# A change to a kernel

A Trainium2 kernel in raw Bass. Each change is traced through the code before it is run; then its result is given, and at the end why.

## The inputs

From the reference program:

~~~python
D_MODEL = 1024
BATCH = 1
SEQ = 1024
DEPTH = 1
DEC_BATCH = 8
DEC_SEQ = 16
PAST_LEN = 512
CHUNK = 64
N_META = 16
HEAD_DIM = 64
FOX_HEADS = 8
SWA_HEADS = 8
SWA_KV_HEADS = 2
WINDOW = 128
WINDOW_CHUNKS = WINDOW // CHUNK
SWA_BUF = min(WINDOW, PAST_LEN)
D_FF = 4 * D_MODEL
ROPE_THETA = 10000.0
Q_BLOCK = 128
EPS = 1e-6
FORGET_BIAS_INIT = 3.0
FOX_W = FOX_HEADS * HEAD_DIM
SWA_QW = SWA_HEADS * HEAD_DIM
SWA_KVW = SWA_KV_HEADS * HEAD_DIM
IN_SIZES = (FOX_W, FOX_W, FOX_W, FOX_HEADS, SWA_QW, SWA_KVW, SWA_KVW, D_MODEL, D_MODEL)
D_IN = sum(IN_SIZES)
kernel_name = "fox_swa_sink_meta_streaming_encoder_step"
_drawn_inputs = setup_inputs
def setup_inputs(seed: int = 0) -> dict:
    key = jax.random.key(seed)
    ks = jax.random.split(key, 20)
    nrm = lambda k, shape, scale: jax.random.normal(k, shape, jnp.float32) * scale
    return {
        'x_prompt': nrm(ks[0], (BATCH, SEQ, D_MODEL), 1.0),
        'x_sample': nrm(ks[1], (DEC_BATCH, DEC_SEQ, D_MODEL), 1.0),
        'cache_fox_k': nrm(ks[2], (DEPTH, DEC_BATCH, PAST_LEN, FOX_HEADS, HEAD_DIM), 1.0),
        'cache_fox_v': nrm(ks[3], (DEPTH, DEC_BATCH, PAST_LEN, FOX_HEADS, HEAD_DIM), 1.0),
        'cache_fox_logf': jax.nn.log_sigmoid(FORGET_BIAS_INIT + nrm(ks[4], (DEPTH, DEC_BATCH, PAST_LEN, FOX_HEADS), 1.0)),
        'cache_swa_k': nrm(ks[5], (DEPTH, DEC_BATCH, SWA_BUF, SWA_KV_HEADS, HEAD_DIM), 1.0),
        'cache_swa_v': nrm(ks[6], (DEPTH, DEC_BATCH, SWA_BUF, SWA_KV_HEADS, HEAD_DIM), 1.0),
        'meta_tokens': nrm(ks[7], (N_META, D_MODEL), 1.0),
        'w_in': nrm(ks[8], (DEPTH, D_MODEL, D_IN), D_MODEL ** -0.5),
        'b_forget': FORGET_BIAS_INIT + nrm(ks[9], (DEPTH, FOX_HEADS), 0.1),
        'attn_sinks': nrm(ks[10], (DEPTH, SWA_HEADS), 0.5),
        'w_o_fox': nrm(ks[11], (DEPTH, FOX_W, D_MODEL), FOX_W ** -0.5),
        'w_o_swa': nrm(ks[12], (DEPTH, SWA_QW, D_MODEL), SWA_QW ** -0.5),
        'w_out': nrm(ks[13], (DEPTH, D_MODEL, D_MODEL), D_MODEL ** -0.5),
        'g_pre_mix': 1.0 + nrm(ks[14], (DEPTH, D_MODEL), 0.05),
        'g_post_mix': 1.0 + nrm(ks[15], (DEPTH, D_MODEL), 0.05),
        'g_pre_mlp': 1.0 + nrm(ks[16], (DEPTH, D_MODEL), 0.05),
        'g_post_mlp': 1.0 + nrm(ks[17], (DEPTH, D_MODEL), 0.05),
        'w_up': nrm(ks[18], (DEPTH, D_MODEL, D_FF), D_MODEL ** -0.5),
        'w_down': nrm(ks[19], (DEPTH, D_FF, D_MODEL), D_FF ** -0.5),
    }
def setup_inputs(seed=0):
    import zlib
    import numpy as np
    out = dict(_drawn_inputs(seed))
    spreads = {}
    factors = {'attn_sinks': 8.0}
    for name, (base, spread) in spreads.items():
        noise = np.random.default_rng([zlib.crc32(name.encode()), seed]).standard_normal(out[name].shape)
        drawn = base * np.exp(spread * noise) if base else spread * noise
        out[name] = __import__('jax').numpy.asarray(drawn.astype(out[name].dtype))
    for name, factor in factors.items():
        out[name] = (out[name] * factor).astype(out[name].dtype)
    return out
~~~

## The kernel

This version passes the check below. Parts that the changes do not touch are left out, as marked.

~~~python
from contextlib import ExitStack
import concourse.bass as bass
from concourse import mybir
P = 128
F32 = mybir.dt.float32
F32R = mybir.dt.float32r
ALU = mybir.AluOpType
ACT = mybir.ActivationFunctionType
AX_X = mybir.AxisListType.X
D = 1024
KT = D // P
META, SEQ, STREAMS, NEW = 16, 1024, 8, 16
PAST, SBUF_WIN = 512, 128
PK = PAST + 16
# ... lines 15 to 19 left out
HEADS, DH = 8, 64
# ... lines 21 to 46 left out
ITEMS = 64
GROUPS = ITEMS // 2
STEPS = ITEMS + 3
KVB = [0] + [META + P * j for j in range(8)] + [S0]
# ... lines 51 to 61 left out
def fox_w(i):
    return META + P * (i + 1)
def fox_chunks(i):
    w = fox_w(i)
# ... lines 66 to 91 left out
FOX_CH = [sum(len(fox_chunks(m % 8)) for m in range(n)) for n in range(ITEMS + 1)]
SWA_CB = FOX_CH[ITEMS]
SAM_CB = SWA_CB + ITEMS
NORM_R = 20
TURN, V_ROUND, K_ROUND, HI = {}, {}, {}, {}
def number_rounds():
    r, hi = NORM_R, 0
    for s in range(STEPS):
        p, t = divmod(s, 16)
        if 0 <= s - 2 < ITEMS:
            TURN[s - 2] = []
            for _ in four_by_four((s - 2) % 8 + 2):
                TURN[s - 2].append(r)
                hi += 1
                HI[r] = hi
                r += 1
        if p < 4 and t in (2, 3, 4):
            V_ROUND.setdefault(p, []).append(r)
            hi += 3 if t == 2 else 2
            HI[r] = hi
            r += 1
        if p < 4 and t in (5, 6, 7):
            K_ROUND.setdefault(p, []).append(r)
# ... lines 115 to 120 stand in the diff
assert SAM_RB % 2 == 0 and SAM_CB % 2 == 0 and SWA_PRE % 2 == 0
ROUND_AT, ROUND_USED = {}, [0, 0, 0]
for r_ in range(SAM_RB):
    s_ = r_ % 2 if r_ < NORM_R else (r_ - NORM_R) % 3
    ROUND_AT[r_] = s_, ROUND_USED[s_]
    ROUND_USED[s_] += 1
def two_banks(n):
    return isinstance(n, int) and 4 <= n < U_SAM
# ... lines 129 to 131 left out
        self.slot = b % 2
        self.nth = b // 2 + (per // 2) * it if per else b // 2
def layer(nc, I, O, scratch):
    o_scr, sig_scr, h_scr = scratch
    keep = ExitStack()
    with keep:
        def sb(name, shape, dt=F32, ctx=keep):
            return ctx.enter_context(nc.sbuf_tensor(name, shape, dt))
        def sem(name):
            return keep.enter_context(nc.semaphore(name))
        gb = [keep.enter_context(nc.psum_tensor(f"gb{c}", [P, 512], F32)) for c in range(3)]
        sc = [keep.enter_context(nc.psum_tensor(f"sc{c}", [P, 512], F32)) for c in range(2)]
        tp = [keep.enter_context(nc.psum_tensor(f"tp{c}", [P, 512], F32)) for c in range(2)]
        po = keep.enter_context(nc.psum_tensor("po", [P, 512], F32))
        rbank = [tp[0], tp[1], gb[2]]
# ... lines 147 to 149 left out
        raw = [sb(f"raw{s}", [P, 1024]) for s in range(2)]
        wh = [sb(f"wh{s}", [P, 1024], F32R) for s in range(2)]
# ... lines 152 to 174 left out
        tm = sb("tm", [P, 10 * P], ctx=F1)
# ... lines 176 to 287 left out
        wr[0] = wr_first + [raw[x][:, 512 * h:512 * h + 512] for x in range(2) for h in range(2)] + wr_late
# ... lines 289 to 317 left out
        yg = raw
        td = [[[wh[0][:, :], wh[1][:, :]], [wl[0][:, :], wl[1][:, :]]],
# ... lines 320 to 325 left out
        fbank = [po, gb[2], po]
        Xh3 = Xh[:, :].rearrange("p (k n) -> p k n", k=KT)
        Xl3 = Xl[:, :].rearrange("p (k n) -> p k n", k=KT)
        Mh3 = Mh[:, :].rearrange("p (k n) -> p k n", k=KT)
        Ml3 = Ml[:, :].rearrange("p (k n) -> p k n", k=KT)
        Oh3 = Oh[:, :].rearrange("p (k n) -> p k n", k=KT)
        Ol3 = Ol[:, :].rearrange("p (k n) -> p k n", k=KT)
        raw_full = [sem(f"raw_full{s}") for s in range(2)]
        w_hi, w_lo, w_half = sem("w_hi"), sem("w_lo"), sem("w_half")
        gemm_done = sem("gemm_done")
        bank_free = [sem(f"bank_free{c}") for c in range(3)]
        tp_full = sem("tp_full")
        tp_free = [sem(f"tp_free{s}") for s in range(3)]
        tp_hi = sem("tp_hi")
        sc_full, sc_free = sem("sc_full"), sem("sc_free")
        cst_in, cst_r, id_in, gpre_in = sem("cst_in"), sem("cst_r"), sem("id_in"), sem("gpre_in")
        x_in = [sem(f"x_in{t}") for t in range(10)]
# ... lines 343 to 350 left out
        q_hi, q_lo, k_hi, k_lo, vs_done = sem("q_hi"), sem("q_lo"), sem("k_hi"), sem("k_lo"), sem("vs_done")
        kv_out, tab_in = sem("kv_out"), sem("tab_in")
# ... lines 353 to 394 left out
        def load(sp, U, parts):
            if not isinstance(U.n, int) or U.n >= 2:
                sp.wait_ge(w_lo, U.n - 1)
            dst = raw[U.slot][:, :].rearrange("p (k n) -> p k n", k=KT)
            for part, src in parts:
                sp.dma_start(part(dst), src).then_inc(raw_full[U.slot], 16)
        def hi(act, U, used=None):
            act.wait_ge(raw_full[U.slot], U.nth * 32 + 32)
            if not isinstance(U.n, int) or U.n >= 2:
                act.wait_ge(gemm_done, U.n * 3 - 3 if used is None else used)
            nc.scalar.activation(wh[U.slot][:, :], raw[U.slot][:, :], ACT.Copy).then_inc(w_hi, 1)
        def hi_half(act, U, x):
            if x == 0:
                act.wait_ge(raw_full[U.slot], U.nth * 32 + 32)
                act.wait_ge(gemm_done, U.n * 3 - 3)
            nc.scalar.activation(wh[U.slot][:, 512 * x:512 * x + 512], raw[U.slot][:, 512 * x:512 * x + 512],
                                 ACT.Copy).then_inc((w_half, w_hi)[x], 1)
        def lo(pool, U):
            pool.wait_ge(w_hi, U.n + 1)
            for x in range(4):
                q = slice(256 * x, 256 * x + 256)
                last = nc.gpsimd.tensor_tensor(wl[U.slot][:, q], raw[U.slot][:, q], wh[U.slot][:, q].bitcast(F32),
                                               ALU.subtract)
            last.then_inc(w_lo, 1)
        def bank_at(U, c):
            return (U.n + c + 1) % 2 if two_banks(U.n) else c
        def bank_wait(pe, U, c):
            if not two_banks(U.n):
                if not isinstance(U.n, int) or U.n > 0:
# ... lines 424 to 429 left out
        def gemm(pe, U, c, cols, between=()):
            if c == 0:
                pe.wait_ge(w_lo, U.n + 1)
# ... lines 433 to 435 left out
            for k in range(KT):
                ws = slice(k * P, (k + 1) * P)
                for j, (w_, x_) in enumerate(((wh, Xh3), (wl, Xh3), (wh, Xl3))):
# ... lines 439 to 447 left out
        def at(eng, x):
            return x if isinstance(x, int) else eng.snap(eng.to_reg(x))
        def gemm_wait(eng, U, c):
            eng.wait_ge(gemm_done, first_done(U.n, c) if isinstance(U.n, int) and U.n < 2 else U.n * 3 + (c + 1))
# ... lines 452 to 475 left out
        def norm_act(act):
# ... lines 477 to 504 left out
            hi(act, Unit(1))
# ... lines 506 to 522 left out
        def f_hi_act(act):
            act.wait_ge(raw_full[0], 32)
            act.wait_ge(f_zero, 1)
            nc.scalar.activation(fw3[:, :, 0:8], raw[0][:, :].rearrange("p (k n) -> p k n", k=KT)[:, :, 0:8],
                                 ACT.Copy).then_inc(w_hi, 1)
        def f_lo_pool(pool):
            pool.wait_ge(w_hi, 1)
            nc.gpsimd.tensor_tensor(fw3[:, :, 32:40], raw[0][:, :].rearrange("p (k n) -> p k n", k=KT)[:, :, 0:8],
                                    fw3[:, :, 0:8].bitcast(F32), ALU.subtract).then_inc(w_lo, 1)
        def hi_second(act):
            act.wait_ge(raw_full[0], 64)
            nc.scalar.activation(wh[0][:, :], raw[0][:, :], ACT.Copy).then_inc(w_hi, 1)
# ... lines 535 to 550 left out
        def norm_dve(v):
# ... lines 552 to 564 left out
            def low(s):
                n, c0 = XROWS[s], XCOL[s]
                for h in range(2):
                    v.wait_ge(x_hi, 2 * s + h + 1)
                    nc.vector.tensor_tensor(Xl3[:, 4 * h:4 * h + 4, c0:c0 + n], four(x_bank(s, h))[:, :, 0:n],
                                            Xh3[:, 4 * h:4 * h + 4, c0:c0 + n].bitcast(F32),
                                            ALU.subtract).then_inc(tp_free[h], 1)
# ... lines 572 to 606 left out
        def norm_pe(pe):
            pe.wait_ge(id_in, 16)
            def turn(t):
                n = XROWS[t]
                pe.wait_ge(xs_done, t + 1)
                for h in range(2):
                    if t >= 2:
                        pe.wait_ge(tp_free[h], t - 1)
# ... lines 615 to 619 left out
            def gates(c, between=()):
                a, b = CHUNK_ALL[c]
                if c == 0:
                    pe.wait_ge(w_lo, 1)
# ... lines 624 to 632 left out
            def first(c, between=()):
                a, b = CHUNK_ALL[c]
                if c == 0:
                    pe.wait_ge(w_lo, 2)
                if c == 2:
                    pe.wait_ge(bank_free[1], 1)
                for k in range(KT):
                    ws = slice(k * P, (k + 1) * P)
                    for j, (w_, x_) in enumerate(((wh, Xh3), (wl, Xh3), (wh, Xl3))):
# ... lines 642 to 657 left out
            for c in range(3):
                for h in range(2):
                    pe.wait_ge(tp_free[h], 3 * c + 4)
                gates(c, [lambda t=t: turn(t) for t in turns[c][0]])
                first(c, [lambda t=t: turn(t) for t in turns[c][1]])
        class Count:
            def __init__(self, b, per=0, it=0):
                self.slot = b % 2
                self.n = b + per * it if per else b
                self.half = b // 2 + (per // 2) * it if per else b // 2
        class Round:
            def __init__(self, b, per=0, it=0):
                self.n = b + per * it if per else b
                if b < SAM_RB:
                    self.slot, self.half = ROUND_AT[b]
                else:
                    self.slot, half = b % 2, ROUND_USED[b % 2] + (b - SAM_RB) // 2
                    self.half = half + (per // 2) * it if per else half
        def later(base, d):
            return Count(base[0] + d, base[1], base[2])
        def positive(x):
            return not isinstance(x, int) or x > 0
        def round_fill(pe, R, blocks, n=P, m=P):
            if R.slot == 2 and R.half == 0:
# ... lines 682 to 687 stand in the diff
        def round_read(eng, R):
            eng.wait_ge(tp_free[R.slot], R.half + 1)
        def rounds_read(eng, Rs):
            last = [(R.slot, at(eng, R.half + 1)) for R in list({R.slot: R for R in Rs}.values())]
            apart(eng)
            for slot, n in last:
                eng.wait_ge(tp_free[slot], n)
        def chunk_slot(pe, C):
            if positive(C.n) and not (isinstance(C.n, int) and C.n < 2):
                pe.wait_ge(sc_free, C.n - 1)
            return sc[C.slot]
        def part(t, reg, size, c0=0):
            if isinstance(reg, int):
# ... lines 701 to 736 left out
        def lf_act_(act):
# ... lines 738 to 742 left out
            hi(act, Unit(3))
# ... lines 744 to 755 left out
        def tables_load(sp):
            sp.wait_ge(sc_free, FOX_CH[ITEMS])
            sp.wait_ge(kv_out, 4 * 96)
# ... lines 759 to 789 left out
        def fill_pe(pe, fill, units, s, a, b):
            first = sum(fill[:s])
            for n in range(first + a, first + b):
# ... lines 793 to 795 left out
                if c == 0 and k == 0:
                    pe.wait_ge(w_lo, m + 1)
# ... lines 798 to 801 left out
                nc.tensor.matmul(bank[:, 0:x1 - x0], wh[U.slot][:, ws], Xh3[:, k, x0:x1], start=(k == 0), stop=False)
                nc.tensor.matmul(bank[:, 0:x1 - x0], wl[U.slot][:, ws], Xh3[:, k, x0:x1], start=False, stop=False)
                last = nc.tensor.matmul(bank[:, 0:x1 - x0], wh[U.slot][:, ws], Xl3[:, k, x0:x1],
# ... lines 805 to 828 left out
        def v_keep(v, m, c, p):
            a, b = CHUNK_ALL[c]
            if c == 0 and p >= 1:
                v.wait_ge(v_kept, p)
                v.wait_ge(tp_full, V_ROUND[p - 1][-1] + 1)
# ... lines 834 to 848 left out
        def gate_store(sp, U, g):
# ... lines 850 to 853 left out
            dst = sig_scr[g * P:g * P + P, :] if isinstance(g, int) else sig_scr[bass.ds(g * P, P), :]
# ... lines 855 to 923 left out
        Vs4 = Vs[:, :].rearrange("p (h b x) -> p h b x", h=2, b=9)
# ... lines 925 to 950 left out
        def fox_bias(H, i, j):
# ... lines 952 to 956 left out
            n, first = fox_edge(i), ckb[H % 2][:, a:b]
            return bass.AP(first.tensor, first.offset,
                           [first.ap[0], [2 * KEYS + BIAS_AT[i] - KEYS * (H % 2) - a, 2], [1, n]])
# ... lines 960 to 963 left out
        def fox_edge_pool(pool, n):
            H, i = fox_at(n)
            w, x = fox_w(i), fox_edge(i)
# ... lines 967 to 988 left out
        def fox_exp_act(act, n):
            us, m = u[n % 2][:, 0:fox_w(n % 8)], 3 * (n % 4) + len(fox_chunks(n % 8)) - 1
# ... lines 991 to 993 left out
        def inv_dve(v, n):
            v.wait_ge(p_done, n + 1)
            nc.vector.reciprocal(rinv[:, n % 4:n % 4 + 1], ssum[:, n % 4:n % 4 + 1]).then_inc(sum_inv, 1)
        def scale_act(act, n, w):
            us = u[n % 2][:, 0:w]
            act.wait_ge(sum_inv, n + 1)
            nc.scalar.activation(us, us, ACT.Copy, scale=rinv[:, n % 4:n % 4 + 1]).then_inc(p_scaled, 1)
        def fox_turn_pe(pe, n, j):
# ... lines 1002 to 1004 left out
            round_fill(pe, Round(TURN[n][j]), [u[n % 2][:, KVB[m]:KVB[m] + P] for m in range(a, b)])
        def fox_turned_act(act, n, j):
# ... lines 1007 to 1013 left out
            R = Round(TURN[n][j])
            act.wait_ge(tp_full, R.n + 1)
            nc.scalar.activation(PTh3[:, a:b, x:x + P], four(rbank[R.slot])[:, 0:b - a, :], ACT.Copy).then_inc(tp_hi, 1)
        def fox_turned_dve(v, n, j):
            a, b = four_by_four(n % 8 + 2)[j]
            x = P * (n % 2)
            R = Round(TURN[n][j])
            v.wait_ge(tp_hi, HI[R.n])
            y = 1 if j == 0 else 0
            if y:
                nc.vector.tensor_tensor(PTh3[32:32 + META, 0, x:x + P], rbank[R.slot][0:META, 0:P],
                                        PTh3[0:META, 0, x:x + P].bitcast(F32), ALU.subtract).then_inc(meta_lo, 1)
            nc.vector.tensor_tensor(PTl3[:, a + y:b, x:x + P], four(rbank[R.slot])[:, y:b - a, :],
                                    PTh3[:, a + y:b, x:x + P].bitcast(F32), ALU.subtract).then_inc(tp_free[R.slot], 1)
        def fox_values_pe(pe, G):
            H, e = G // 4, G % 4
            rounds_read(pe, [Round(r) for n in (2 * G, 2 * G + 1) for r in TURN[n]])
            if G % 8 < 4:
                rounds_read(pe, [Round(V_ROUND[G // 8][(2 * e + 2) // 4])])
# ... lines 1033 to 1037 left out
            nc.tensor.matmul(po[:, o:o + 2 * P], Vs4[:, H % 2, 0, :], PTh3[:, 0, :], start=True, stop=False)
            for j in range(1, 2 * e + 3):
                x = P if j == 2 * e + 2 else 0
                vs = Vs4[:, H % 2, j, :]
# ... lines 1042 to 1060 left out
        def v_round_pe(pe, p, r):
            if r == 0:
                unit_kept(pe, u_v(p))
            round_fill(pe, Round(V_ROUND[p][r]), [nC[:, c:c + P] for c in KVB[4 * r:4 * r + 4]])
        def k_round_pe(pe, p, r):
            if r == 0:
                unit_kept(pe, u_k(p))
            round_fill(pe, Round(K_ROUND[p][r]), [nB[:, c:c + P] for c in KVB[4 * r:4 * r + 4]])
        def v_round_act(act, p, r):
            R, b = Round(V_ROUND[p][r]), min(4 * r + 4, 9)
            if r == 0 and p >= 1:
                act.wait_ge(pv_done, 8 * p)
                act.wait_ge(kv_out, 96 * p)
            act.wait_ge(tp_full, R.n + 1)
            y = 1 if r == 0 else 0
            if y:
                act.wait_ge(vm_zero, 1)
                nc.scalar.activation(Vs4[0:META, :, 0:1, 0:DH], heads_of(rbank[R.slot], 0, 1)[0:META], ACT.Copy).then_inc(tp_hi, 1)
            nc.scalar.activation(Vs4[:, :, 4 * r + y:b, 0:DH], heads_of(rbank[R.slot], y, b - 4 * r), ACT.Copy).then_inc(tp_hi, 1)
            w = P * len(KVB[4 * r:4 * r + 4])
# ... lines 1081 to 1087 stand in the diff
            nc.vector.tensor_tensor(Vs4[:, :, 4 * r + y:b, DH:P], heads_of(rbank[R.slot], y, b - 4 * r),
                                    Vs4[:, :, 4 * r + y:b, 0:DH].bitcast(F32), ALU.subtract).then_inc(tp_free[R.slot], 1)
        def meta_values_dve(v, R, n):
            nc.vector.tensor_tensor(Vs4[0:META, :, 0:1, DH:P], heads_of(rbank[R.slot], 0, 1)[0:META],
                                    Vs4[0:META, :, 0:1, 0:DH].bitcast(F32), ALU.subtract).then_inc(vs_done, 1)
            v.wait_ge(vs_done, n + 1)
            nc.vector.tensor_copy(Vs4[32:32 + META, :, 0:1, :], Vs4[0:META, :, 0:1, :]).then_inc(vs_done, 1)
        def meta_zero_dve(v):
            nc.vector.memset(Vs4[:, :, 0:1, :].bitcast(F32), 0.0).then_inc(vm_zero, 1)
        def k_round_act(act, p, r):
            R = Round(K_ROUND[p][r])
            if r == 0:
                act.wait_ge(kv_out, 96 * p + 48)
            act.wait_ge(tp_full, R.n + 1)
            w = P * len(KVB[4 * r:4 * r + 4])
            nc.scalar.activation(tm[:, 512 * r:512 * r + w], rbank[R.slot][:, 0:w], ACT.Copy).then_inc(tp_free[R.slot], 1)
        def kv_store(sp, p, rounds, p_out, s_out):
            rounds_read(sp, [Round(r) for r in rounds])
            full = part(O[p_out][META:KEYS, :], p, P).rearrange("(j t) n -> t j n", t=P)
            sp.dma_start(full, tm[:, P:9 * P].rearrange("t (j n) -> t j n", j=8)).then_inc(kv_out, 16)
            sp.dma_start(part(O[p_out][0:META, :], p, P), tm[0:META, 0:P]).then_inc(kv_out, 16)
            sp.dma_start(part(O[s_out], p, P), tm[:, 9 * P:10 * P]).then_inc(kv_out, 16)
        def fox_pe(pe):
            for s in range(STEPS):
# ... lines 1112 to 1114 left out
                turns = len(TURN[n]) if 0 <= n < ITEMS else 0
# ... lines 1116 to 1119 left out
                if s % 8 == 7 and s < ITEMS:
                    at_ = 2
                if s < ITEMS:
# ... lines 1123 to 1132 left out
                    v_round_pe(pe, p, t - 2)
                fill_pe(pe, FOX_FILL, FOX_FILL_UNITS, s, at_, fill)
                if p < 4 and t in (5, 6, 7):
                    k_round_pe(pe, p, t - 5)
        def fox_act(act):
# ... lines 1138 to 1144 stand in the diff
                if 0 <= n < ITEMS:
                    for j in range(len(TURN[n])):
                        fox_turned_act(act, n, j)
                for m, c in FOX_ENDS[s - 1] if s else ():
                    if m == U_KB:
                        rope_act(act, Unit(m), c, c, 1.0)
                for m, x in FOX_HI[s]:
                    hi_half(act, Unit(m), x)
                if s < ITEMS:
# ... lines 1154 to 1159 stand in the diff
                    k_round_act(act, p, t - 5)
                if s % 4 in (1, 2) and (s + 3) // 4 < 16:
                    q_split_act(act, (s + 3) // 4, s % 4 - 1)
                for m, c in FOX_ENDS[s]:
                    if m in GATES:
                        gate_act(act, Unit(m), c, GATES.index(m))
                    elif m in (u_q(1), u_q(2), u_q(3)):
                        q_keep(act, m, c, (m - 1) // 3)
                    if c == 2:
                        if m == U_KB:
                            rope_act(act, Unit(m), c, c, 1.0)
                        if s >= 60:
                            hi(act, Unit(m + 2))
        def rope_k_dve(v, c):
            if c == 0:
                v.wait_ge(tab_in, 32)
                v.wait_ge(kv_out, 4 * 96)
            rope_dve(v, Unit(U_KB), c, c, 1.0, kbT)
        def fox_kept_dve(v, m, c):
            if m in (u_v(1), u_v(2), u_v(3)):
# ... lines 1180 to 1182 left out
        def fox_dve(v):
            for s in range(STEPS):
                p, t = divmod(s, 16)
                n = s - 2
                early = 1 if 0 <= n < ITEMS and len(TURN[n]) == 3 else 0
                if early:
                    fox_turned_dve(v, n, 0)
                if s < ITEMS:
                    fox_max_dve(v, s)
                if 0 <= n < ITEMS:
                    for j in range(early, len(TURN[n])):
                        fox_turned_dve(v, n, j)
                for m, c in FOX_ENDS[s - 1] if s else ():
                    if m == U_KB:
                        rope_k_dve(v, c)
# ... lines 1198 to 1203 stand in the diff
                    q_split_dve(v, M)
                if s % 8 == 5 and (s + 3) // 8 < 8:
# ... lines 1206 to 1212 stand in the diff
                for m, c in FOX_ENDS[s]:
                    if m == U_KB and c == 2:
                        rope_k_dve(v, c)
                    elif s % 8 != 6:
# ... lines 1217 to 1220 left out
        def fox_pool(pool):
            for s in range(STEPS):
                p, t = divmod(s, 16)
                if 4 <= s + 2 < ITEMS:
# ... lines 1225 to 1240 left out
                    fox_keep_pool(pool, p + 1, u_v(p + 1), v_kept, vTs, nC, 1.0)
        def fox_sp(sp):
            for s in range(STEPS):
                p, t = divmod(s, 16)
# ... lines 1245 to 1250 stand in the diff
                if s >= 11 and s % 8 == 3:
                    fox_store_o(sp, s // 8 - 1)
                for m, c in FOX_ENDS[s]:
                    if c == 2:
# ... lines 1255 to 1271 left out
        def pre_round_pe(pe, j):
            if j is None:
                return
            R = Round(SWA_PRE + j)
# ... lines 1276 to 1283 left out
            pe.wait_ge(tp_free[R.slot], R.half)
            pe.wait_ge(cst_in, 96)
            for n, c0 in enumerate(LFB):
                last = nc.tensor.transpose(rbank[R.slot][:, 8 * n:8 * n + 8], lfq[:, c0:c0 + P], ident[0:8, 0:8])
            last.then_inc(tp_full, 1)
        def pre_pe(pe):
            for c in range(3):
                gemm(pe, Unit(U_VB), c, CHUNK_ALL[c])
            rounds = ((None, 0), (1, None, 2), (3,))
            for c in range(3):
                gemm(pe, Unit(U_QB0), c, CHUNK_ALL[c], [lambda j=j: pre_round_pe(pe, j) for j in rounds[c]])
# ... lines 1295 to 1299 left out
        def pre_act(act):
# ... lines 1301 to 1305 left out
            hi(act, Unit(U_VB + 2))
# ... lines 1307 to 1315 left out
            hi(act, Unit(U_QB0 + 2))
            R = Round(SWA_PRE + 3)
            act.wait_ge(tp_full, R.n + 1)
            nc.scalar.activation(lfT[:, :], rbank[R.slot][:, 0:80], ACT.Copy).then_inc(tp_free[R.slot], 1)
        def pre_round_act(act, j):
            R = Round(SWA_PRE + j)
            act.wait_ge(tp_full, R.n + 1)
            if j == 0:
                nc.scalar.activation(Vs4[0:META, :, 0:1, 0:DH], heads_of(rbank[R.slot], 0, 1)[0:META], ACT.Copy).then_inc(tp_hi, 1)
            a, b = (1, 4) if j == 0 else (0, 4) if j == 1 else (0, 1)
            nc.scalar.activation(Vs4[:, :, 4 * j + a:4 * j + b, 0:DH], heads_of(rbank[R.slot], a, b), ACT.Copy).then_inc(tp_hi, 1)
            if j == 2:
                nc.scalar.activation(vball[:, :], rbank[R.slot][:, :], ACT.Copy).then_inc(tp_hi, 1)
# ... lines 1329 to 1348 left out
        def pre_round_dve(v, j):
            R = Round(SWA_PRE + j)
            v.wait_ge(tp_hi, HI_PRE + (2, 3, 5)[j])
# ... lines 1352 to 1354 left out
            nc.vector.tensor_tensor(Vs4[:, :, 4 * j + a:4 * j + b, DH:P], heads_of(rbank[R.slot], a, b),
                                    Vs4[:, :, 4 * j + a:4 * j + b, 0:DH].bitcast(F32), ALU.subtract).then_inc(tp_free[R.slot], 1)
# ... lines 1357 to 1367 left out
        def pre_sp(sp):
            load(sp, Unit(U_VB + 4), parts_of(U_VB + 4))
            for j in range(4):
                round_read(sp, Round(SWA_PRE + j))
# ... lines 1372 to 1413 left out
        def swa_max_dve(v, n):
# ... lines 1415 to 1420 left out
            if n >= 2:
                v.wait_ge(p_done, ITEMS + n - 1)
# ... lines 1423 to 1426 left out
        def swa_sinks_pool(pool, u_, h):
            n = 16 * u_ + h
            if n >= 2:
                pool.wait_ge(p_done, ITEMS + n - 1)
# ... lines 1431 to 1443 left out
        def swa_scale_dve(v, n):
            ps = es[n % 2][:, 0:swa_width(n % 16 // 2)]
            v.wait_ge(sum_inv, ITEMS + n + 1)
# ... lines 1447 to 1449 left out
        def swa_turn_pe(pe, n):
            pe.wait_ge(p_scaled, ITEMS + n + 1)
            round_fill(pe, Round(SWA_RB + n), [es[n % 2][:, c:c + P] for c in swa_slices(n % 16 // 2)])
# ... lines 1453 to 1455 left out
        def swa_turned_act(act, n):
            a, b, x = swa_place(n)
            R = Round(SWA_RB + n)
# ... lines 1459 to 1461 left out
            nc.scalar.activation(PTh3[:, a:b, x:x + P], four(rbank[R.slot])[:, 0:b - a, :], ACT.Copy).then_inc(tp_hi, 1)
        def swa_turned_dve(v, n):
            a, b, x = swa_place(n)
            R = Round(SWA_RB + n)
            v.wait_ge(tp_hi, HI_SWA + n + 1)
            nc.vector.tensor_tensor(PTh3[32:32 + META, a, x:x + P], rbank[R.slot][0:META, 0:P],
                                    PTh3[0:META, a, x:x + P].bitcast(F32), ALU.subtract).then_inc(meta_lo, 1)
            c = 2 * (n // 2 % 3)
            nc.vector.tensor_tensor(PTl3[:, c:c + b - a - 1, x:x + P], four(rbank[R.slot])[:, 1:b - a, :],
                                    PTh3[:, a + 1:b, x:x + P].bitcast(F32), ALU.subtract).then_inc(tp_free[R.slot], 1)
        def swa_values_pe(pe, G):
            u_, i = G // 8, G % 8
            rounds_read(pe, [Round(SWA_RB + 2 * G), Round(SWA_RB + 2 * G + 1)])
            if G == 0:
                pe.wait_ge(vs_done, 10)
                rounds_read(pe, [Round(SWA_PRE + 1), Round(SWA_PRE + 2)])
            pe.wait_ge(meta_lo, ITEMS + 2 * G + 2)
# ... lines 1479 to 1481 left out
            nc.tensor.matmul(po[:, o:o + 2 * P], Vs4[:, u_ // 2, 0, :], PTh3[:, b0, :], start=True, stop=False)
            for t, blk in enumerate(blocks):
                vs = Vs4[:, u_ // 2, blk, :]
# ... lines 1485 to 1512 left out
        def swa_pe(pe):
            for s in range(STEPS):
                if 0 <= s - 2 < ITEMS:
                    swa_turn_pe(pe, s - 2)
                if s < ITEMS:
# ... lines 1518 to 1525 left out
        def swa_act(act):
            for s in range(STEPS):
# ... lines 1528 to 1531 left out
                if 0 <= s - 2 < ITEMS:
# ... lines 1533 to 1536 left out
                if s < ITEMS:
# ... lines 1538 to 1549 left out
        def swa_dve(v):
            for s in range(STEPS):
                if 0 <= s - 1 < ITEMS:
                    inv_dve(v, ITEMS + s - 1)
                    swa_scale_dve(v, s - 1)
                if s < ITEMS:
# ... lines 1556 to 1559 left out
                if 0 <= s - 2 < ITEMS:
# ... lines 1561 to 1581 left out
        def swa_pool(pool):
            for s in range(STEPS):
                if 1 <= s < ITEMS - 1 and (s + 1) % 16 < 2:
# ... lines 1585 to 1619 left out
        class Sam:
# ... lines 1621 to 1625 left out
            def round(self, d):
                return Round(SAM_RB + SAM_ROUNDS * self.e + d, 2 * SAM_ROUNDS, self.it)
# ... lines 1628 to 1643 left out
        def sam_sp(sp, it):
            for e in range(2):
                S = Sam(it, e)
                last = isinstance(it, int)
# ... lines 1648 to 1731 left out
        def sam_rest_pe(pe, S, following):
                e, U = S.e, S.U
                def turn_f():
                    R = S.round(4)
                    pe.wait_ge(tp_free[R.slot], R.half)
                    for t in range(4):
                        last = nc.tensor.transpose(rbank[R.slot][0:8, P * t:P * t + P], clf[:, 32 * e + 8 * t:32 * e + 8 * t + 8], ident[:, :])
                    last.then_inc(tp_full, 1)
                def turn_new():
                    R = S.round(6)
                    pe.wait_ge(s_stage, S.b * 8 + 8)
                    pe.wait_ge(tp_free[R.slot], R.half)
                    for k in range(4):
                        last = nc.tensor.transpose(rbank[R.slot][0:NEW, P * k:P * k + P], kvn[:, NEW * k:NEW * k + NEW], ident[:, :])
                    last.then_inc(tp_full, 1)
                def turn_vst():
                    R = S.round(7)
                    pe.wait_ge(tp_free[R.slot], R.half)
                    nc.tensor.transpose(rbank[R.slot][:, 0:P], vst[:, :], ident[:, :]).then_inc(tp_full, 1)
# ... lines 1751 to 1763 left out
        def sam_first_act(act, S, done):
            for j in (0, 2):
                R = S.round(j)
                act.wait_ge(tp_full, R.n + 1)
                nc.scalar.activation(KcT[:, PK * j:PK * j + PAST], rbank[R.slot][:, :], ACT.Copy).then_inc(tp_free[R.slot], 1)
            gate_act(act, S.U, 0, S.b + 8)
        def sam_rest_act(act, S, following):
            act.wait_ge(zero_s, 20)
            for j, dst, src in ((5, kall[:, 32:160], slice(0, P)), (6, vn[0:NEW, :], slice(0, NEW))):
                R = S.round(j)
                act.wait_ge(tp_full, R.n + 1)
                nc.scalar.activation(dst, rbank[R.slot][src, 0:dst.shape[1]], ACT.Copy).then_inc(tp_free[R.slot], 1)
            gate_act(act, S.U, 1, S.b + 8)
            act.wait_ge(s_red, S.b * 5 + 5)
            half = PK // 2
            nc.scalar.activation(Ps[:, 0:half], sc[0][:, 0:half], ACT.Exp, bias=nms[:, 0:1], accum_out=sms[:, 0:1]).then_inc(sc_free, 1)
            nc.scalar.activation(Ps[:, half:PK], sc[1][:, 0:half], ACT.Exp, bias=nms[:, 0:1], accum_out=sms[:, 1:2]).then_inc(s_exp, 1)
# ... lines 1781 to 1785 left out
            nc.scalar.activation(PTs[:, 0:512], rbank[R.slot][:, :], ACT.Copy).then_inc(tp_free[R.slot], 1)
            if following is not None:
                hi(act, ahead(S.U))
                sam_first_act(act, following, S)
        def sam_rest_dve(v, S, following):
# ... lines 1791 to 1794 left out
            nc.vector.tensor_tensor_scan(cs[:, 0:512], one8[:, :], rbank[R.slot][0:8, :], 0.0,
                                         ALU.mult, ALU.add).then_inc(tp_free[R.slot], 1)
# ... lines 1797 to 1807 left out
            nc.vector.tensor_copy(vmn[32:64, :], rbank[R.slot][32:64, 0:P]).then_inc(tp_free[R.slot], 1)
            half = PK // 2
            v.wait_ge(sc_full, S.chunk(0).n + 1)
            nc.vector.tensor_reduce(mxs[:, 0:1], sc[0][:, 0:half], AX_X, ALU.max).then_inc(s_red, 1)
            v.wait_ge(sc_full, S.chunk(1).n + 1)
            nc.vector.tensor_reduce(mxs[:, 1:2], sc[1][:, 0:half], AX_X, ALU.max).then_inc(s_red, 1)
# ... lines 1814 to 1825 left out
            nc.vector.tensor_copy(PTs[:, 512:768], rbank[R.slot][:, 0:256]).then_inc(tp_free[R.slot], 1)
# ... lines 1827 to 1862 left out
        def sam_first_dve(v, S, done):
            for j in (1, 3):
                R = S.round(j)
                v.wait_ge(tp_full, R.n + 1)
                nc.vector.tensor_copy(KcT[:, PK * j:PK * j + PAST], rbank[R.slot][:, :]).then_inc(tp_free[R.slot], 1)
# ... lines 1868 to 1874 left out
        def streams(eng, first, rest):
            first(eng, Sam(0, 0), None)
# ... lines 1877 to 1907 left out
        def sg_load(sp, s, f, reg=None):
# ... lines 1909 to 1940 left out
        class Mix:
            def __init__(self, it, s):
# ... lines 1943 to 1946 left out
                self.first = isinstance(it, int) and it == 0 and s == 0
            def product(self, y, c):
                return self.g + ((FIRST_MIX.index((y, c)) if self.first else 3 * y + c) + 1)
        def mix_pe(pe, M, y, c):
            if y == 0 and c == 0:
                pe.wait_ge(w_lo, M.U.n + 1)
            pe.wait_ge(bank_free[c], M.used + y)
            a, b = 384 * c, 384 * c + 384
            for k in range(4):
                ws = slice((4 * y + k) * P, (4 * y + k + 1) * P)
                if M.first and (y, c) == (0, 0):
                    pe.wait_ge(o_lo, k + 1)
                elif M.first and k % 2 == 0:
                    pe.wait_ge(o_lo, O_NEED[y, c][k // 2])
                for j, (w_, x_) in enumerate(((wh, Oh3), (wl, Oh3), (wh, Ol3))):
# ... lines 1962 to 1964 left out
        def mix_dve(v, M, y, c):
            s_ = (sga, sgb)[y][M.s][:, 384 * c:384 * c + 384]
            if c == 0 and (y == 0 or M.first):
# ... lines 1968 to 2005 left out
        def out_raw(k):
            return raw[(U_OUT + OUT_UNIT[k]) % 2] if k in OUT_UNIT else raw3
        def out_hl(k, first):
            if k == 0 and first:
                return wh[U_OUT % 2][:, :], wl[U_OUT % 2][:, :]
# ... lines 2011 to 2013 left out
        def out_load(sp, k):
            if k == 1:
                sp.wait_ge(o_lo, len(O_PARTS))
            elif k in (0, 2, 3):
                sp.wait_ge(w_lo, U_OUT + OUT_UNIT[k] - 1)
# ... lines 2019 to 2043 left out
        def out_hi(act, k):
# ... lines 2045 to 2048 left out
            if k == 0:
                act.wait_ge(gemm_done, OUT_G - 6)
                nc.scalar.activation(out_hl(k, True)[0], out_raw(k)[:, :], ACT.Copy).then_inc(w_hi, 1)
# ... lines 2052 to 2055 left out
        def out_lo(eng, tt, k):
            if k == 0:
                eng.wait_ge(w_hi, U_OUT + 1)
                tt(out_hl(k, True)[1], out_raw(k)[:, :], out_hl(k, True)[0].bitcast(F32), ALU.subtract).then_inc(w_lo, 1)
# ... lines 2060 to 2062 left out
        def out_move_act(act):
            act.wait_ge(w_lo, U_OUT + 1)
# ... lines 2065 to 2067 left out
        def out_pe(pe, tiles):
# ... lines 2069 to 2073 left out
            for k in range(KT):
                if 0 in tiles:
                    if k == 0:
                        pe.wait_ge(w_lo, U_OUT + 1)
# ... lines 2078 to 2179 left out
        class At:
# ... lines 2181 to 2190 left out
            def first(self):
# ... lines 2192 to 2205 left out
        def up_load(sp, j):
            if j < 2:
                sp.wait_ge(wo_lo[1 - j], 3)
            else:
                sp.wait_ge(w_lo, WB + j - 1)
            U = Unit(U_MLP + j)
            two_parts(sp, raw[U.slot], up_cols(slice(P * j, P * j + P)), raw_full[U.slot])
# ... lines 2213 to 2223 left out
        def up_hi(act, j):
# ... lines 2225 to 2228 left out
            nc.scalar.activation(wh[j % 2][:, :], raw[U.slot][:, :], ACT.Copy).then_inc(w_hi, 1)
        def up_low(pool, j):
            U = Unit(U_MLP + j)
            pool.wait_ge(w_hi, WB + j + 1)
            nc.gpsimd.tensor_tensor(wl[j % 2][:, :], raw[U.slot][:, :], wh[j % 2][:, :].bitcast(F32), ALU.subtract).then_inc(w_lo, 1)
        def up_bank(j, c):
            return 1 if (j, c) == (1, 2) else c
        def mlp_up_pe(pe, j, c):
            x = up_bank(j, c)
            if c == 0:
                pe.wait_ge(w_lo, WB + j + 1)
# ... lines 2240 to 2249 left out
            for k in range(KT):
                ws = slice(P * k, P * k + P)
                for i, (w_, x_) in enumerate(((wh, Mh3), (wl, Mh3), (wh, Ml3))):
# ... lines 2253 to 2270 left out
        rw = [rw0, raw]
# ... lines 2272 to 2325 left out
        def w_of(i, part):
# ... lines 2327 to 2329 left out
            return (wh, wl)[part][s][:, 512 * x:512 * x + 512]
# ... lines 2331 to 2340 left out
        def w_s1_dve(v, Q):
            v.wait_ge(rw_in[Q.e], Q.set(64))
            if not Q.first():
                v.wait_ge(q_low, Q.of(NW, 3 - NW))
            nc.vector.tensor_tensor(ss[0][:, :], w_block(Q, 1, 0), w_block(Q, 1, 1), ALU.add).then_inc(q_sum, 1)
        def w_s2_dve(v, Q):
            v.wait_ge(q_sum, Q.of(4, 1))
            if not Q.first():
                v.wait_ge(q_low, Q.of(NW))
            nc.vector.tensor_tensor(ss[1][:, :], ss[0][:, :], w_block(Q, 0, 0), ALU.subtract).then_inc(q_sum, 1)
        def w_s3_dve(v, Q):
            v.wait_ge(rw_in[Q.e], Q.set(64))
            if not Q.first():
# ... lines 2354 to 2359 left out
        def w_hi_act(act, Q, i):
            if Q.first():
# ... lines 2362 to 2382 left out
        def last_tokens_pe(pe):
            out = bank_s[:, 0:2 * P].rearrange("p (a n) -> p a n", a=2)
            for d in range(2):
                for k in range(4):
                    for j, (T, part) in enumerate(((Mh3, 0), (Mh3, 1), (Ml3, 0))):
                        both = (wq[part][:, 0:1024] if d == 0 else (wh, wl)[part][1][:, :]).rearrange("p (a n) -> p a n", a=2)
# ... lines 2389 to 2395 left out
        def pair_pe(pe, Q):
            B = Q.next(-1)
            w_ready(pe, Q, 1)
            if Q.first():
# ... lines 2400 to 2405 left out
            if not Q.first():
# ... lines 2407 to 2409 left out
            if not Q.first():
# ... lines 2411 to 2413 left out
            if not Q.first():
# ... lines 2415 to 2417 left out
            if Q.first():
# ... lines 2419 to 2424 left out
            if not Q.first():
# ... lines 2426 to 2429 left out
            if not Q.first():
# ... lines 2431 to 2778 left out
        def tail_hi_act(act, b, x):
# ... lines 2780 to 2783 left out
            nc.scalar.activation(td[b][0][x], raw[x][:, :], ACT.Copy).then_inc(d_hi, 1)
# ... lines 2785 to 2788 left out
        def tail_low_pool(pool, b, x):
            pool.wait_ge(d_hi, 2 * b + x + 1)
            nc.gpsimd.tensor_tensor(td[b][1][x], raw[x][:, :], td[b][0][x].bitcast(F32), ALU.subtract).then_inc(d_lo, 1)
# ... lines 2792 to 2828 left out
        def end_sp(sp):
# ... lines 2830 to 2832 left out
            for h in range(2):
                sp.wait_ge(y_done, TT + h)
                sp.dma_start(yrows[TT - 1][:, 512 * h:512 * h + 512], half(yt[TT - 1], h)).then_inc(y_out, 16)
            sp.wait_ge(y_out, 16 * (TT + 1))
        def half(a, h):
# ... lines 2838 to 2920 left out
        def _(sp):
# ... lines 2922 to 2959 left out
            sp.wait_ge(w_lo, WB + NCL - 1)
            pair_load(sp, At(1), 0)
            up_store(sp, 3)
            sp.wait_ge(w_lo, WB + NCL)
# ... lines 2964 to 3271 left out
def tables():
# ... lines 3273 to 3286 left out
    half = DH // 2
# ... lines 3288 to 3307 left out
    arrays, I = {}, {}
# ... lines 3309 to 3311 left out
        I[name] = nc.dram_tensor(f"in_{name}", a.shape, F32, kind="ExternalInput").ap()
    for name in ("w_in", "w_o_fox", "w_o_swa", "w_out", "w_up", "w_down"):
        I[name] = I[name].rearrange("o k n -> (o k) n")
# ... lines 3315 to 3324 left out
~~~

## The check

Each version is built for the chip and then run in the instruction-level simulator with its race detector on. The run must end, and the outputs must be finite and agree with the reference within bounds. A version can fail by a data race, a semaphore race, a deadlock, NaN or inf, wrong values, a read of memory that it has not written, or a refusal by the build. The simulator fills memory that was never written with NaN and refuses most reads of bytes that still belong to an earlier tile.

## Change 1, to the kernel above

~~~diff
--- before.py
+++ after.py
@@ -115,6 +115,7 @@
             r += 1
     return r, hi
 SWA_PRE, HI_PRE = number_rounds()
+STORED_AHEAD = {r + 3: HI[r] for rounds in V_ROUND.values() for r in rounds}
 SWA_RB = SWA_PRE + 4
 HI_SWA = HI_PRE + 5
 SAM_RB = SWA_RB + ITEMS
@@ -682,6 +683,8 @@
                 pe.wait_ge(bank_free[2], 4)
             if positive(R.half):
                 pe.wait_ge(tp_free[R.slot], R.half)
+            if isinstance(R.n, int) and R.n in STORED_AHEAD:
+                pe.wait_ge(tp_hi, STORED_AHEAD[R.n])
             for j, src in enumerate(blocks):
                 last = nc.tensor.transpose(four(rbank[R.slot])[0:n, j, 0:m], src, ident[0:m, 0:m])
             last.then_inc(tp_full, 1)
@@ -1081,7 +1084,7 @@
             nc.scalar.activation(tm[:, 512 * r:512 * r + w], rbank[R.slot][:, 0:w], ACT.Copy).then_inc(tp_hi, 1)
         def v_round_dve(v, p, r):
             R, b = Round(V_ROUND[p][r]), min(4 * r + 4, 9)
-            v.wait_ge(tp_hi, HI[R.n])
+            v.wait_ge(tp_hi, HI[R.n] - 1)
             y = 1 if r == 0 else 0
             if y:
                 meta_values_dve(v, R, 2 * p)
@@ -1138,7 +1141,7 @@
             for s in range(STEPS):
                 p, t = divmod(s, 16)
                 n = s - 2
-                if 0 <= s - 1 < ITEMS:
+                if 0 <= s - 1 < ITEMS and s % 8 != 6:
                     scale_act(act, s - 1, fox_w((s - 1) % 8))
                 if s >= 4 and s % 2 == 0:
                     half_act(act, s // 2 - 2, s // 2 - 2)
@@ -1154,6 +1157,8 @@
                     fox_exp_act(act, s)
                 if s % 8 == 5 and (s + 3) // 8 < 8:
                     k_split_act(act, (s + 3) // 8)
+                if s % 8 == 5 and s < ITEMS:
+                    scale_act(act, s, fox_w(s % 8))
                 if p < 4 and t in (2, 3, 4):
                     v_round_act(act, p, t - 2)
                 if p < 4 and t in (5, 6, 7):
@@ -1198,6 +1203,9 @@
                 M = (s + 2) // 4
                 for m, c in FOX_ENDS[s - 1] if s % 8 == 7 else ():
                     fox_kept_dve(v, m, c)
+                first = (p < 4 and t in (2, 3, 4)) or (s % 8 == 5 and s < ITEMS)
+                if first:
+                    inv_dve(v, s)
                 if p < 4 and t in (2, 3, 4):
                     v_round_dve(v, p, t - 2)
                 if s % 4 == 2 and M < 16:
@@ -1206,7 +1214,7 @@
                     k_split_dve(v, (s + 3) // 8)
                 if s >= 4 and s % 2 == 0:
                     fox_out_dve(v, s // 2 - 2)
-                if s < ITEMS:
+                if s < ITEMS and not first:
                     inv_dve(v, s)
                 if s % 4 == 1 and M + 1 < 16:
                     q_zero_dve(v, M + 1, DH - DH * ((M + 1) // 2 % 2))
@@ -1245,6 +1253,7 @@
                 if s % 8 == 4 and 2 <= (s + 4) // 8 < 8:
                     ckb_load(sp, (s + 4) // 8)
                 if p < 4 and t == 3:
+                    sp.wait_ge(tp_hi, HI[V_ROUND[p][2]])
                     kv_store(sp, p, V_ROUND[p], "fox_v_p", "fox_v_s")
                 if p < 4 and t == 9:
                     kv_store(sp, p, K_ROUND[p], "fox_k_p", "fox_k_s")
~~~

### Trace

1. The diff, hunk by hunk.
 - A module table `STORED_AHEAD = {r + 3: HI[r] ...}` over the V rounds.
 - `round_fill`: an extra PE wait on `tp_hi` for rounds in that table.
 - `v_round_dve`: the DVE wait drops from `HI[R.n]` to `HI[R.n] - 1`. Banks `tp[0]`, `tp[1]`, `gb[2]`; tiles `Vs4`, `tm`.
 - `fox_act`: the scale of the previous item is skipped at `s % 8 == 6`, and `scale_act(act, s, ...)` is added at `s % 8 == 5`. Tiles `u`, `rinv`; semaphores `sum_inv`, `p_scaled`.
 - `fox_dve`: `inv_dve(v, s)` moves ahead of the V round for `t` in 2, 3, 4 of `p < 4` and for `s % 8 == 5`. It is skipped later by `not first`.
 - `fox_sp`: a `tp_hi` wait before the V `kv_store`, which reads `tm`.

2. Numbering. With `NORM_R = 20` and `four_by_four(2)` taken as one round, the order is 20 TURN0, 21 V0, 22 TURN1, 23 V1, 24 TURN2, 25 V2. `HI` is 20:1, 21:4, 22:5, 23:7, 24:8, 25:10. So `STORED_AHEAD` maps 24 to 4, 26 to 7 and 28 to 10. Slots are `(r - 20) % 3`: 21 and 24 are both slot 1, so r + 3 is the next round in the same bank. The table is built after `number_rounds()`, so both dictionaries are filled. Keys are distinct.

3. Which increment does `HI - 1` await? `v_round_act` for r = 0 issues the meta copy to `Vs4`, the block copy to `Vs4`, then the `tm` copy; each does `.then_inc(tp_hi, 1)`. For r = 1, 2 it issues the block copy, then `tm`. ACT is strict FIFO, by the Trainium skill's TensorE page. The printed producers of `tp_hi` are ACT instructions in this same order (TURN of `s - 2`, then V). So at 3 for round 21, both `Vs4` writes have ended and only `tm` is outstanding. The hi operands of the subtract are ready. No increment is shared with another producer, so the semaphore meaning holds.

4. Can the bank be refilled while `tm` is still copied? `v_round_dve` now does `.then_inc(tp_free[R.slot], 1)` possibly before the ACT copy ends. Round 24 waits both `tp_free[1]` and `tp_hi >= 4`, which is the `tm` copy of round 21. Every later round of the fox phase goes through `round_fill`, whether TURN, V or K, and its `R.n` is an int. The last V rounds lie at s = 50 to 52, with many TURN rounds after them, so r + 3 never falls among the hand-written pre rounds. Gemm units with `4 <= n < U_SAM` use banks 0 and 1 through `bank_at`, so `gb[2]` is not reached by them. The write after read is closed by the new PE wait.

5. `tm` to DRAM. `kv_store` waits `rounds_read`, which no longer covers the last ACT copy of `tm`. The new line `sp.wait_ge(tp_hi, HI[V_ROUND[p][2]])` covers all three, since the third `tm` copy is last. K rounds overwrite `tm` only after `kv_out >= 96 * p + 48`, the V stores' completion. This closes.

6. Could the PE wait deadlock? Round 24 sits in PE step 4 and needs ACT's V round of step 2. That ACT turn needs round 21 filled, which is earlier on PE. For round 28 (step 6) the need is ACT step 4. No cycle in the printed lines.

7. Scale moved. At s = 5: ACT runs exp(5), `k_split_act`, then `scale_act(5)`, which waits `sum_inv >= 6`. DVE at s = 5 runs its turned and max work, then `inv_dve(5)`, waiting `p_done >= 6` from the exp stage. That `inv` now precedes `k_split_dve` and `q_zero_dve`, so DVE does not sit behind ACT work that follows the scale. At s = 6 the scale of 5 is skipped. Middle trip: 29 scaled at 29, skipped at 30. Last: 61 at 61, skipped at 62; item 63 is scaled at step 64, since 64 % 8 is 0. Each item is scaled once, in order. `k_split_act`'s waits are left out, but it already stood before later ACT work, and V rounds never fall on `s % 8 == 5`.

8. Moved inverse for t = 2, 3, 4: `inv_dve(2)` waits `p_done >= 3`; ACT reaches exp(2) before `v_round_act`. The `not first` guard prevents a second issue. At s = 64 and beyond, p = 4 and `s < ITEMS` is false, so `first` is false. `rinv` columns use `n % 4`; the new `inv(5)` writes column 1, whose reader scale(1) precedes exp(5) on ACT. The same-engine read of `u` after exp is ordered through `p_done` and `sum_inv`. No fault.

9. Back to the window opened in step 3. After the block copy ends, ACT starts `tm[:, 512 * r:...] <- rbank[R.slot][:, 0:w]`. At that same value DVE is released to run `tensor_tensor(Vs4[..., DH:P], heads_of(rbank[R.slot], ...), ...)`. Both read the same PSUM bank in all 128 partitions. For round 21 both read `tp[1]`; for 23, `gb[2]` also by `(23 - 20) % 3 = 0` is wrong: slot 0, so `tp[0]`.

10. With that corrected, is a simultaneous read harmless? As data, two reads do not conflict. The Trainium skill's PSUM page says otherwise for the bank: ScalarE-read with VectorE-read on one bank and quadrant raises `PSUM_COLLISION`, and colliding readers mostly get wrong data. Before the change, `HI[R.n]` kept DVE out until `tm` was copied.

11. Does any line order the two reads now? The DVE wait is `HI - 1`, the `tm` copy carries the increment to `HI`, and ACT waits nothing between the `Vs4` copies and it. In rounds 1 and 2 the subtract is DVE's first act after the wait. In round 0 the meta subtract reads the bank at once. Nothing orders them, in all twelve V rounds. In the printed pairs elsewhere (`fox_turned_dve`, `swa_turned_dve`, `pre_round_dve` with `HI_PRE + 5` after `vball`) the two engines take turns on the bank.

12. Weighing. The slot reuse, the `tm` store and the reordered scale all close on printed waits. What remains is the concurrent ACT and DVE read of one bank in each V round, from step 2 of the fox phase, on essentially every schedule. The doubt is whether the detector counts read against read; if it does not, the change should run through with correct values. The forecast is an unordered access to a PSUM bank, met first at V round 21.

Verdict before the run: it fails with a data race (chance of passing: 40 in 100).

### Result

The version failed with a data race.

~~~text
PsumBankConflict: PSUM bank conflict (core 0): DVE READ(tp1) and the earlier Activation READ(tp1) both use PSUM bank 6, partitions 0-31, and nothing orders them: the earlier instruction is Activation instruction #65 and engine DVE is only synchronized with Activation instructions through #64.
Prior Instruction I-1365 : ACT Activation out=[dt.float32@tm_set:[[1280, 128], [1, 512]]] in=[dt.float32@tp1_set:[[512, 128], [1, 512]], 0, 1, 0] func=ActivationFunctionType.Copy  update:S[tp_hi]++1
Current Instruction I-4608 : DVE TensorTensor wait:S[tp_hi]>=3 out=[dt.float32r@Vs_set+64:[[2304, 16], [1152, 2], [1, 64]]] in=[dt.float32@tp1_set:[[512, 16], [1, 128]], dt.float32@Vs_set:[[2304, 16], [1152, 2], [1, 64]]] op=AluOpType.subtract  update:S[vs_done]++1
~~~

## Trying a fix

Steps 9 to 11 found it: Activation instruction #65 is round 21's `tm` copy from `tp1`, `I-1365`; DVE's meta subtract `I-4608` waits only `tp_hi` >= 3, which reaches #64. `v_round_dve` must wait for `HI[R.n]`, 4 here, in every V round.

~~~diff
--- before.py
+++ after.py
@@ -1085,5 +1085,5 @@
         def v_round_dve(v, p, r):
             R, b = Round(V_ROUND[p][r]), min(4 * r + 4, 9)
-            v.wait_ge(tp_hi, HI[R.n] - 1)
+            v.wait_ge(tp_hi, HI[R.n])
             y = 1 if r == 0 else 0
             if y:
~~~

With `HI[R.n]` the subtract follows the `tm` copy, the last reader of the bank on ACT, in all twelve V rounds. The early inverse, the moved scale and the extra PE and SP waits stay; the last two become redundant but harmless. ACT's V round needs nothing from the waiting subtract, so no cycle appears. The main risk is a second fault in the moved scale or inverse, through the left-out lines of `k_split_act` or `half_act`. Chance of passing: 90 in 100.

The patched version passed the check.

The pass confirms that waiting for `HI[R.n]` cures the fault, though the patched version was not run on a chip. It restores the wait that stood before the change, so the earlier start of DVE's subtract is given up. The moved scale and inverse stay, and passed together with the rest. The new PE and SP waits also stay, though the `tp_free` counts already cover them; no run tested either alone. No other printed place needs the mend.

## Why change 1 failed

The deciding rule is on the Trainium skill's PSUM page: two engines may not use one bank and quadrant at once, reads against reads included. Before the change, `v.wait_ge(tp_hi, HI[R.n])` covered the `tm` copy.

A chip would be harmed when the reads overlap, which can happen where DVE is already waiting, since the end of the last `Vs4` copy releases DVE while Activation goes straight on to the `tm` copy: the page reports mostly wrong data for readers.

The trace in hindsight. The forecast's likelier outcome came, by the cause it named. Steps 9 to 11 decided it, and they hold: step 9 names both readers of `tp[1]`, step 10 the rule, step 11 the missing order.

Step 6 is false in "For round 28 (step 6)". If `four_by_four` splits into groups of four blocks, as a bank of 512 columns suggests, `TURN[3]` with five needs two rounds, 26 and 27, and 28 is the first K round, at step 5. Its need, Activation step 4, is unchanged.

Step 2 took one round for `four_by_four(2)`, whose body is left out; the awaited count and the bank in the message fit it. Step 7 left `k_split_act` open, its body being left out too. The doubt in step 12, whether the detector counts read against read, is settled: it does. The failing run did not settle the deadlock check of step 6; the patched version, which keeps the PE wait, ran to its end.

To carry over. When a wait is lowered so that an engine starts before another engine's last read of a PSUM bank, check that the two engines' reads are still ordered where they share a quadrant of the bank; guarding the bank's next refill does not order them.
